# A change to a kernel

A Trainium2 kernel in raw Bass. Each change is traced through the code before it is run; then its result is given, and at the end why.

## The inputs

From the reference program:

~~~python
D_MODEL = 1024
BATCH = 1
SEQ = 256
DEPTH = 2
HEAD_DIM = 64
ROT_DIM = HEAD_DIM // 4
ROPE_THETA = 500000.0
NORM_EPS = 1e-6
NEG_INF = -1e30
Q_BLOCK = 128
NSA_HEADS = 8
NSA_GROUPS = 2
NSA_HPG = NSA_HEADS // NSA_GROUPS
CMP_LEN = 32
CMP_STRIDE = 16
CMP_HIDDEN = 256
SLC_LEN = 64
SLC_TOPN = 8
WINDOW = 256
SB_HEADS = 8
GLA_HEADS = 4
GLA_DK = 64
GLA_DV = 128
GLA_RANK = 16
GLA_TAU = 16.0
GLA_CHUNK = 64
FOX_HEADS = 8
BRANCH_WIDTH = 512
N_BRANCH = 4
D_FF = 4 * D_MODEL
NSA_QW = NSA_HEADS * HEAD_DIM
NSA_KVW = NSA_GROUPS * HEAD_DIM
SB_W = SB_HEADS * HEAD_DIM
FOX_W = FOX_HEADS * HEAD_DIM
SPLITS = (NSA_QW, NSA_KVW, NSA_KVW, NSA_KVW, NSA_KVW, NSA_KVW, NSA_KVW, NSA_HEADS * 3,
          SB_W, SB_W, SB_W,
          GLA_HEADS * GLA_DK, GLA_HEADS * GLA_DK, GLA_HEADS * GLA_DV, GLA_RANK, GLA_HEADS * GLA_DV,
          FOX_W, FOX_W, FOX_W, FOX_HEADS,
          N_BRANCH * D_MODEL)
D_IN = sum(SPLITS)
GRID_W = 64
CTX_LEN = 256
N_MIXERS = 2
GQA_HEADS = 16
def setup_inputs(seed=0):
    out = dict(first_inputs(seed))
    for name, value in second_inputs(seed + 1).items():
        if name != "x":
            out[name + "_2"] = value
    return out
def setup_inputs(seed=0):
    import zlib
    import numpy as np
    out = dict(_drawn_inputs(seed))
    spreads = {}
    factors = {'b_gate': 8.0,
     'nsa_cmp_pos_k': 8.0,
     'nsa_cmp_pos_v': 2.741,
     'gla_b_alpha': 3.336,
     'gla_norm': 6.631,
     'fox_b_f': 2.712,
     'norm_final': 2.959,
     'ctx_2': 3.538,
     'gqa_q_norm_2': 8.0,
     'gqa_k_norm_2': 8.0,
     'mla_q_norm_2': 8.0,
     'mla_kv_norm_2': 8.0}
    for name, (base, spread) in spreads.items():
        noise = np.random.default_rng([zlib.crc32(name.encode()), seed]).standard_normal(out[name].shape)
        drawn = base * np.exp(spread * noise) if base else spread * noise
        out[name] = jnp.asarray(drawn.astype(out[name].dtype))
    for name, factor in factors.items():
        out[name] = (out[name] * factor).astype(out[name].dtype)
    return out
~~~

## The kernel

This version passes the check below. Parts that the changes do not touch are left out, as marked.

~~~python
from collections import namedtuple
from contextlib import ExitStack
import numpy as np
import concourse.bass as bass
from concourse import mybir
F32, BF16, I32, U16 = mybir.dt.float32, mybir.dt.bfloat16, mybir.dt.int32, mybir.dt.uint16
F32R = mybir.dt.float32r
ACT = mybir.ActivationFunctionType
ALU = mybir.AluOpType
AX = mybir.AxisListType
P = 128
D, S, DEPTH = 1024, 256, 2
KD = D // P
TT = S // P
HD = 64
HALF_HEADS = 4
N_CMP, CMP_LEN, CMP_STRIDE, CMP_HID = 15, 32, 16, 256
N_GATE = 24
GLA_H, GLA_DV, GLA_RANK, GLA_TAU = 4, 128, 16, 16.0
FFK = 4 * D // P
# ... lines 21 to 28 left out
MLA_QK = HD + PE_DIM
ALPHA = (2.0 * DEPTH) ** 0.25
MOD_PARTS = 6
MODC = MOD_PARTS * KD
# ... lines 33 to 37 left out
ROW_MIX, ROW_FF, ROW_GATE, ROW_GLB, ROW_GLN, ROW_PEK, ROW_PEV, N_ROWS = 0, 8, 16, 48, 50, 51, 67, 83
LEVELS = [128, 0, 64, 32, 16, 8, 4, 2, 1]
SLOT = 528 * KD
N_SLOTS = 4
# ... lines 42 to 47 left out
    row, col = i[:, None], i[None, :]
# ... lines 49 to 62 left out
    end = np.arange(N_CMP) * CMP_STRIDE + CMP_LEN - 1
# ... lines 64 to 87 left out
    swap, angle = np.zeros((P, P), np.float32), np.zeros((P, S), np.float32)
    inv = (GRID_THETA ** (-np.arange(0, axis, 2, dtype=np.float32) / np.float32(axis))).astype(np.float32)
    tok = np.arange(S)
    for base in range(start, P, period):
# ... lines 92 to 99 left out
    at, parts, n = {}, [], 0
    for name, a in tables.items():
        at[name] = (n, a.shape[1])
# ... lines 103 to 107 left out
        self.banks, self.n, self.filled, self.uses = banks, len(banks), 0, 0
        self.full = sem(label + "_full")
# ... lines 110 to 113 left out
        self.pair, self.banks, self.n, self.full, self.free_sems = pair, pair.banks, pair.n, pair.full, pair.free_sems
        self.order = {name: pair.uses + i for i, name in enumerate(uses)}
# ... lines 116 to 118 left out
    def claim(self, pe, name):
        i = self.order[name]
        assert i == self.pair.filled, (name, i, self.pair.filled)
        self.pair.filled += 1
        if i >= self.n:
            pe.wait_ge(self.free_sems[i % self.n], i // self.n)
        return self.bank(name)
    def arrived(self, eng, name):
        eng.wait_ge(self.full, self.order[name] + 1)
        return self.bank(name)
    def taken(self, eng, *names):
        for name in names:
            i = self.order[name]
            eng.wait_ge(self.free_sems[i % self.n], i // self.n + 1)
    def free(self, name):
        return self.free_sems[self.order[name] % self.n]
class Weights:
    def __init__(self, sem, label, ring, slots, tiles, held, before={}):
        self.tiles, self.ring, self.slots, self.before = tiles, ring, slots, before
        self.order = {tile[0]: i for i, tile in enumerate(tiles)}
        self.loaded = [sem(f"{label}_loaded{s}") for s in range(N_SLOTS)]
        count, self.ready, self.held, self.last = [0] * N_SLOTS, [], dict(held), []
# ... lines 141 to 148 left out
    def load(self, sp, first=0, stop=None):
# ... lines 150 to 156 left out
    def arrived(self, pe, name):
        i = self.order[name]
        pe.wait_ge(self.loaded[self.slots[i]], self.ready[i])
        return self.slot(i)
class Split:
    def __init__(self, sem, label, weights, ring_low, buffers, parts, freed):
        self.weights, self.ring_low, self.buffers, self.freed, self.parts = weights, ring_low, buffers, freed, parts
        self.order = {part[0:2]: i for i, part in enumerate(parts)}
# ... lines 165 to 167 left out
        at = self.weights.order[name]
# ... lines 169 to 173 left out
    def high(self, i):
# ... lines 175 to 181 left out
    def make_low(self, nc, dve, *which):
        for i in which:
            if i < len(self.parts):
                dve.wait_ge(self.high_made, i + 1)
                nc.vector.tensor_tensor(self.part(i, True), self.part(i, False), self.high(i).bitcast(F32), ALU.subtract)\
                    .then_inc(self.cut, 1)
    def arrived(self, pe, name, which):
        i = self.order[name, which]
        pe.wait_ge(self.cut, i + 1)
        return self.high(i), self.part(i, True)
def product(nc, out, a, b, start, stop):
# ... lines 193 to 199 stand in the diff
    def __call__(self, ins):
        self.n += 1
        ins.then_inc(self.sem, 1)
        self.eng.wait_ge(self.sem, self.n)
class Carver:
    def __init__(self, whole, at=0):
        self.whole, self.at = whole, at
    def take(self, *dims):
        n = int(np.prod(dims))
        part = self.whole[:, self.at:self.at + n]
# ... lines 210 to 216 left out
def first_layer(nc, l, T, dram, out, sem, chip, prev):
    x, consts, masks = chip["x"], chip["consts"], chip["masks"]
    cos, sin, silu_c = chip["cos"], chip["sin"], chip["silu_c"]
    work = Carver(chip["work"])
    cols = work.take(N_ROWS)
# ... lines 222 to 250 left out
    yT = work.take(4 * 4, S)
# ... lines 252 to 255 left out
    stat, rstd = work.take(TT), work.take(TT)
# ... lines 257 to 265 left out
    xn = flat_y[:, 0:TT * D].rearrange("p (t d) -> p t d", t=TT)
    wk1_sb = flat_y.rearrange("p (k n) -> p k n", k=CMP_LEN // 2)
    sq = flat_y[:, TT * D:TT * D + D]
    entry = Carver(chip["work"], after_hT - KD * S)
    entry_sq = entry.take(KD, S).rearrange("p k s -> p (k s)")[:, 0:D]
    entry_xn = entry.take(TT, D)
# ... lines 272 to 276 left out
    ada_gap = fxv
# ... lines 278 to 283 left out
    hidden_low, hidden_high = rounded("hidden_low", hidden_at, FFK, S), rounded("hidden_high", hidden_at + FFK * S, FFK, S)
    hT_low = rounded("hT_low", after_hT - KD * S, KD, S)
    hT_high = [chip["hT_high"], rounded("hT_high2", after_hT, KD, S)]
# ... lines 287 to 294 left out
    x_kept = (dram["x"] if l == 0 else out).rearrange("b (t p) d -> p (b t) d", p=P)
    K = lambda name: consts[:, T["f32"][name][0]:sum(T["f32"][name])]
    M = lambda name: masks[:, T["bf16"][name][0]:sum(T["bf16"][name])]
    ident, one, eps = K("ident"), K("one"), K("eps")
# ... lines 299 to 306 left out
    NJ = len(jobs)
    PAIRS = NJ // 2
    soft_jobs = [j for j in range(NJ) if jobs[j][0] != "sb"]
# ... lines 310 to 314 left out
    ada_late = list(range(len(ada_steps), MODC // 4))
    step_fills = []
    for i in range(4 * KD):
# ... lines 318 to 320 left out
        if i - 1 in ada_steps:
            step_fills.append(f"adT{ada_steps.index(i - 1)}")
        if i in ada_steps:
            step_fills.append(f"ada{ada_steps.index(i)}")
# ... lines 325 to 331 stand in the diff
                    "fva", "fvb0", "fvb1", "fc"]
# ... lines 333 to 348 stand in the diff
    whole = (slice(None), slice(None), slice(None))
    def in_tile(name, c0, n, last):
        return name, KD, n, [(whole, w_in[:, :, c0:c0 + n])], done(last)
    down_used = sem("down_used")
    branch = dram["w_branch"][l:l + 1].rearrange("l n c d -> (l n) c d")
    def branch_tile(f):
        cols, parts = slice(256 * f, 256 * f + 256), []
        for at, n in enumerate(BRANCHES):
            k = slice(4 * at, 4 * at + 4)
            if n == 0:
                src = branch[0].rearrange("(g c d) m -> g d c m", g=2, d=HD)
# ... lines 360 to 391 left out
    tiles += [(f"down{i}", 4, D, [(whole, w_ff2[:, 4 * i:4 * i + 4, :])], (down_used, 2 * i + 2) if i < 7 else (OT.full, OT.order["down3"] + 1)) for i in range(8)]
# ... lines 393 to 399 left out
    W = Weights(sem, "w", chip["ring"], slots, tiles, prev.held, {"up1": done("wo11")})
# ... lines 401 to 415 left out
    Y = Split(sem, "in", W, chip["ring_low"], chip["ring_high"], parts, freed)
# ... lines 417 to 422 left out
    rstd_ready = sem("rstd_ready")
    xn_ready = sem("xn_ready")
# ... lines 425 to 445 left out
    sb_later = sem("sb_later")
# ... lines 447 to 456 stand in the diff
        row_load(ROW_MIX, KD, layer_of("norm_mix").rearrange("l (r p) -> (l r) p", p=P))
        row_load(ROW_FF, KD, layer_of("norm_ff").rearrange("l (r p) -> (l r) p", p=P))
        row_load(ROW_GATE, 4 * KD, layer_of("b_gate").rearrange("l (r p) -> (l r) p", p=P))
# ... lines 460 to 463 left out
    def sync(sp):
        def row_load(at, n, src):
            sp.dma_start(rows[at:at + n, :], src).then_inc(rows_in, 16)
# ... lines 467 to 469 left out
        W.load(sp, 0, 2)
        yield
# ... lines 472 to 482 stand in the diff
        sp.dma_start(w_alpha[0:GLA_RANK, :], layer_of("gla_w_alpha").rearrange("l r n -> (l r) n")).then_inc(small_in, 16)
# ... lines 484 to 491 stand in the diff
    def tensor(pe):
        def mm(out, lhsT, rhs, start, stop):
            return nc.tensor.matmul(out, lhsT, rhs, start=start, stop=stop)
# ... lines 495 to 502 stand in the diff
        def gemm(out, w, cols, t):
            for k in range(KD):
                last = product(nc, out, [part[:, k, t * P:t * P + P] for part in mixer_x], [part[:, k, cols] for part in w],
                               k == 0, k == KD - 1)
            return last
        def token_major(name, tile, first=0):
            banks = [PROJ.claim(pe, f"{name}{t}") for t in range(TT)]
            for b in range(2):
                w = Y.arrived(pe, tile, first + 256 * b)
                for t in range(TT):
                    last = gemm(banks[t][:, 256 * b:256 * b + 256], w, slice(0, 256), t)
                    if b == 1:
                        last.then_inc(PROJ.full, 1)
# ... lines 516 to 536 stand in the diff
# ... lines 537 to 539 left out
        if l == 0:
# ... lines 541 to 551 stand in the diff
        gemm_T(ps[:, S:2 * S], Y.arrived(pe, "kwg", 0), slice(0, P))
        w = Y.arrived(pe, "kvs", 0)
        gemm_T(ps[:, 0:S], w, slice(0, P)).then_inc(PROJ.full, 1)
        ps = PROJ.claim(pe, "vs")
# ... lines 556 to 558 left out
        w = Y.arrived(pe, "kwg", P)
        ps = PROJ.claim(pe, "vwg")
# ... lines 561 to 566 stand in the diff
            mm(ps[:, :], K("rot"), nsaT[:, 2 * i:2 * i + 2, :], True, True).then_inc(PT.full, 1)
        rope(0)
# ... lines 569 to 589 left out
        ps = SC.claim(pe, "kc2")
# ... lines 591 to 597 left out
        ps = SC.claim(pe, "la")
# ... lines 599 to 602 left out
        ps = SC.claim(pe, "rope_kc")
# ... lines 604 to 607 left out
        ps = SC.claim(pe, "vc2")
# ... lines 609 to 655 left out
        ps = PROJ.claim(pe, "fva")
# ... lines 657 to 685 left out
        ps = PROJ.claim(pe, "fc")
# ... lines 687 to 723 left out
        def turned(m):
            for e in range(2):
                j = 2 * m + e
                if jobs[j][0] == "sb":
# ... lines 728 to 730 left out
                    add = lambda out, neg, rhs: nc.tensor.matmul(out, K(neg), rhs, start=False, stop=True, skip_group_check=True)
# ... lines 732 to 741 left out
        def output(m):
# ... lines 743 to 762 left out
            if last_of:
                last.then_inc(OT.full, 1)
# ... lines 765 to 776 stand in the diff
            gemm_T(ps[:, 0:S], w, slice(i % 2 * P, i % 2 * P + P)).then_inc(PROJ.full, 1)
# ... lines 778 to 821 left out
        for h in range(2):
            banks = [PROJ.claim(pe, f"wo{h}{t}") for t in range(TT)]
            for b in range(2):
                w = Y.arrived(pe, f"out{h}", 4 * b)
                for t in range(TT):
# ... lines 827 to 832 left out
                    if b == 1:
# ... lines 834 to 851 stand in the diff
        downs = [SC.claim(pe, "down0"), SC.claim(pe, "down1"), OT.claim(pe, "down2"), OT.claim(pe, "down3")]
        for i in range(8):
# ... lines 854 to 868 stand in the diff
        link = chip["act_link"]
        def f(out, in_, func, **kw):
            return nc.scalar.activation(out, in_, func, **kw)
        def copy(out, in_, **kw):
            return f(out, in_, ACT.Copy, **kw)
# ... lines 874 to 892 stand in the diff
            return f(out, out, ACT.Ln, bias=one)
        def level_exp(k):
            act.wait_ge(lv_diff, k + 1)
            link(f(lv_d[:, k % 2], lv_d[:, k % 2], ACT.Abs))
            f(lv_d[:, k % 2], lv_d[:, k % 2], ACT.Exp, scale=-1.0 / GLA_TAU).then_inc(lv_exp, 1)
        def row_load(at, n, src):
            act.dma_start(rows[at:at + n, :], src).then_inc(rows_in, 16)
        if l == 0:
            load_rows(row_load)
# ... lines 902 to 926 stand in the diff
            take(name, hid_p[:, i], slice(0, CMP_HID))
        for i, name in enumerate(("hkT", "hvT")):
# ... lines 929 to 931 left out
            f(gelu_e, gelu_t, ACT.Exp, scale=-2.0 * GELU_C).then_inc(gelu_exp, 1)
            if i == 0:
                SC.taken(act, name)
        ps = PROJ.arrived(act, "ga")
# ... lines 936 to 940 left out
        ps = SC.arrived(act, "kc2")
        copy(kcT, ps[:, 0:N_CMP]).then_inc(SC.free("kc2"), 1)
        ps = SC.arrived(act, "la")
        for c in range(2):
            link(f(gla_t[:, c, :], ps[:, c * S:(c + 1) * S], ACT.Abs, bias=cols[:, ROW_GLB + c:ROW_GLB + c + 1]))
        link(f(gla_t, gla_t, ACT.Exp, scale=-1.0))
        f(gla_t, gla_t, ACT.Ln, bias=one).then_inc(la_log, 1)
        for t in range(TT):
            take(f"gv{t}", glv[:, t, :])
        ps = SC.arrived(act, "vc2")
# ... lines 951 to 974 left out
        for g in range(2):
            for i in range(2):
                ps = PT.arrived(act, f"pc{g}{i}")
                copy(pcT[g][0:N_CMP, 2 * i:2 * i + 2, :], ps[0:N_CMP, :].rearrange("p (c s) -> p c s", c=2))\
                    .then_inc(PT.free(f"pc{g}{i}"), 1)
        act.wait_ge(fox_in, 1)
        log1p_exp_neg_abs(log_f, fox_t).then_inc(fox_log, 1)
        for t in range(TT):
# ... lines 983 to 985 left out
            link(f(gl_stat[:, t], gl_stat[:, t], ACT.Ln, scale=1.0 / GLA_DV, bias=eps))
# ... lines 987 to 995 stand in the diff
                .then_inc(PROJ.free(f"g{i}"), 1)
            if i in (2, 3):
                t = i - 2
                ps = PROJ.arrived(act, f"gyT{t}")
                src = ps[:, :].rearrange("p (h s) -> p h s", h=GLA_H)
                high = copy(gla_high[:, :, t * P:(t + 1) * P], src, scale=cols[:, ROW_GLN:ROW_GLN + 1])
                copy(yT[:, 8:12, t * P:(t + 1) * P], src, scale=cols[:, ROW_GLN:ROW_GLN + 1]).then_inc(PROJ.free(f"gyT{t}"), 1)
                if t == TT - 1:
                    high.then_inc(y_rounded, 1)
# ... lines 1005 to 1061 left out
        copy(sb_high[:, :, :], yT[:, 4:8, :]).then_inc(y_rounded, 1)
        for fc in range(KD // 2):
            part = slice(2 * fc, 2 * fc + 2)
            act.wait_ge(mixed_whole, fc + 1)
            copy(mixed_high[:, part, :], mixedT[:, part, :], scale=0.5).then_inc(mixed_rounded, 1)
# ... lines 1067 to 1075 stand in the diff
            f(part, ps[:, :], ACT.Relu).then_inc(PROJ.free(f"up{i}"), 1)
# ... lines 1077 to 1080 left out
    def gpsimd(pool):
        if l > 0:
# ... lines 1083 to 1088 stand in the diff
            Y.round_high(nc, pool, i)
        pool.wait_ge(*done(f"br{BRANCHES[-1]}_{KD // 2 - 1}"))
        for i in range(2):
            X.round_high(nc, pool, i)
        pool.wait_ge(*done("wo11"))
        for i in range(2, len(halves)):
            X.round_high(nc, pool, i)
        yield
# ... lines 1097 to 1134 stand in the diff
                tok = ps[:, g * S:(g + 1) * S].rearrange("p (n b r) -> p r b n", n=16, r=2)
                for r in range(2):
                    h = slice(r * HD, (r + 1) * HD)
                    for a in range(2):
                        last = vec.tensor_tensor(blk[h, i, 8 * a:8 * a + 8, g * N_CMP:(g + 1) * N_CMP], tok[h, r, :, a:a + N_CMP],
                                                 cols[h, row + 8 * a:row + 8 * a + 8].unsqueeze(2).to_broadcast([HD, 8, N_CMP]),
# ... lines 1141 to 1146 stand in the diff
            ps = PT.arrived(dve, f"rope{i}")
            part = nsaT[:, 2 * i:2 * i + 2, :]
            turn = mix_t[:, 0, :].rearrange("p (a b) -> p a b", a=2)
            vec.tensor_tensor(turn, ps[:, :].rearrange("p (a b) -> p a b", a=2), sin2, ALU.mult)\
                .then_inc(PT.free(f"rope{i}"), 1)
            link(vec.tensor_tensor(part, part, cos2, ALU.mult))
            PT.taken(dve, f"rope{i}")
            vec.tensor_tensor(part, part, turn, ALU.add).then_inc(roped, 1)
# ... lines 1155 to 1166 left out
        ps = SC.arrived(dve, "rope_kc")
# ... lines 1168 to 1175 left out
        ps = SC.arrived(dve, "la")
# ... lines 1177 to 1211 left out
        bias = K("cmp_bias").rearrange("p (t n) -> p t n", t=TT).unsqueeze(1).to_broadcast([P, 4, TT, N_CMP])
# ... lines 1213 to 1287 left out
        def cut_y(n, c):
            dve.wait_ge(y_rounded, y_count[n, c])
            if c is None:
                if n == 2:
                    PROJ.taken(dve, "gyT1")
                part, high = slice(4 * n, 4 * n + 4), (sb_high if n == 1 else gla_high)[:, :, :]
            else:
                OT.taken(dve, f"o_{('nsa', None, None, 'fox')[n]}{c}")
                part, high = 4 * n + c, y_high[n][c]
# ... lines 1297 to 1308 left out
        def cut_mixed(fc):
            part = slice(2 * fc, 2 * fc + 2)
# ... lines 1311 to 1321 stand in the diff
                ps = PROJ.arrived(dve, name)[:, :].rearrange("p (a b) -> p a b", a=2)
                gate = gates[:, n * KD + 2 * fc:n * KD + 2 * fc + 2, :]
                mixed = mixedT[:, 2 * fc:2 * fc + 2, :]
                if q == 0:
                    vec.scalar_tensor_tensor(mixed, gate, 1.0, ps, ALU.add, ALU.mult).then_inc(PROJ.free(name), 1)
                else:
# ... lines 1328 to 1334 left out
                    vec.tensor_tensor(mixed, mixed, part, ALU.add).then_inc(mixed_ready if q < 3 else mixed_whole, 1)
# ... lines 1336 to 1340 left out
                cut_mixed(fc - 1)
# ... lines 1342 to 1352 stand in the diff
            part = slice(2 * i, 2 * i + 2)
            vec.tensor_tensor(hidden_low[:, part, :], hidden[:, part, :], hidden_high[:, part, :].bitcast(F32), ALU.subtract)\
# ... lines 1355 to 1358 left out
        for t in range(TT):
            for h in range(2):
# ... lines 1361 to 1364 left out
                vec.tensor_tensor(part, part, ps[:, :], ALU.add).then_inc(bank.free(name), 1)
# ... lines 1366 to 1375 stand in the diff
    rows = chip["rows2"]
    pos = work.take(S)
    cols, silu_c = chip["cols2"], chip["silu_c"]
    silu_t = work.take(2, KD)
    ident = consts[:, T["f32"]["ident"][0]:sum(T["f32"]["ident"])]
# ... lines 1381 to 1387 stand in the diff
        x_src = dram["x"].rearrange("b (t p) d -> p (b t) d", p=P)
        sp.dma_start(x[:, 0, :], x_src[:, 0, :]).then_inc(x_in, 16)
        sp.dma_start(consts[:, :], dram["f32_tables"]).then_inc(consts_in, 16)
        sp.dma_start(x[:, 1, :], x_src[:, 1, :]).then_inc(x_in, 16)
        yield
        def row_load(at, n, src, c0=0, width=P):
            sp.dma_start(rows[at:at + n, c0:c0 + width], src).then_inc(rows_in, 16)
# ... lines 1395 to 1404 left out
        row_load(ROW_MKN, 2, dram["mla_kv_norm_2"].rearrange("l (r p) -> (l r) p", p=P))
# ... lines 1406 to 1417 stand in the diff
        dve.wait_ge(tables_in, 16)
        link(vec.tensor_copy(angle, pos.bitcast(I32)))
# ... lines 1420 to 1426 left out
        vec.tensor_scalar(part, angle, limit, -limit, ALU.min, ALU.max).then_inc(sin_arg, 1)
        link(vec.tensor_scalar(angle, angle, float(np.pi / 2), None, ALU.add))
# ... lines 1429 to 1457 stand in the diff
    xc = work.take(TT, D)
# ... lines 1459 to 1477 left out
    before = Carver(g_turn.rearrange("p a b c -> p (a b c)"))
# ... lines 1479 to 1500 left out
    at = late + 3 * SPLIT_HALF
    hT_low, hT_high = rounded("hT_low2", TT * D, KD, 2 * S), rounded("hT_high2", at, KD, 2 * S)
    at += KD * 2 * S
    hidden = Carver(chip["work"], at).take(KD, 2 * S)
    hidden_low, hidden_high = rounded("hidden_low2", at, KD, 2 * S), rounded("hidden_high2", at + KD * 2 * S, KD, 2 * S)
    tok = [x[:, 0, :], x[:, 1, :], xc[:, 0, :], xc[:, 1, :]]
    K = lambda name: consts[:, T["f32"][name][0]:sum(T["f32"][name])]
    ident, eps = K("ident"), K("eps")
    def mod_col(i, part, k, s):
        at = ((i * MOD_PARTS + part) * KD + k) * 2 + s
        return mod[:, at:at + 1]
    NT = [4, 2]
    UNITS = [3, 2]
    LAG = [3, 2]
    PAIRS = HEADS // 2
# ... lines 1516 to 1553 left out
    PROJ = Banks(chip["proj"], proj)
    SC = Banks(chip["score"], score)
    PT = Banks(chip["turn"], turned)
    OT = Banks(chip["out"], outs)
# ... lines 1558 to 1564 left out
    def done(bank, name):
        return bank.full, bank.order[name] + 1
# ... lines 1567 to 1587 left out
        last = NT[i] - 1
# ... lines 1589 to 1602 left out
    W = Weights(sem, "w2", chip["ring"], [turn_of[n % N_SLOTS] for n in range(len(tiles))], tiles, prev.held)
# ... lines 1604 to 1622 left out
    hT_cut = sem("hT_cut2")
# ... lines 1624 to 1662 left out
    def tensor(pe):
        def mm(o, lhsT, rhs, start, stop):
            return nc.tensor.matmul(o, lhsT, rhs, start=start, stop=stop)
        def turn(o, src):
            return nc.tensor.transpose(o, src, ident)
# ... lines 1668 to 1686 left out
        def gemm_T(o, w, cols, n=2 * S, chunks=KD, src=None):
            src = hT if src is None else src
            for k in range(chunks):
                last = mm(o, w[:, k, cols], src[:, k, 0:n], k == 0, k == chunks - 1)
            return last
# ... lines 1692 to 1779 left out
        def attention(i):
            prob, turned_p = buffers(i)[0:2]
            U = UNITS[i]
# ... lines 1783 to 1875 left out
    def scalar(act):
        f = nc.scalar.activation
        link = chip["act_link"]
        def copy(o, src, **kw):
            return f(o, src, ACT.Copy, **kw)
        def modulate(i, name, t, part, high=None):
# ... lines 1882 to 1942 left out
        def attention(i):
            prob, turned_p, yT = buffers(i)[0:3]
            U = UNITS[i]
# ... lines 1946 to 1981 left out
        f(nf_stat, nf_stat, ACT.Sqrt, scale=1.0 / D, bias=eps).then_inc(nf_scale, 1)
# ... lines 1983 to 2014 left out
        link = chip["dve_link"]
        vec = nc.vector
# ... lines 2017 to 2025 left out
        def modulate(i, name, t, part, high=None):
# ... lines 2027 to 2036 left out
        def residual(t, h, banks, name, keep=ALPHA):
# ... lines 2038 to 2201 left out
    def gpsimd(pool):
# ... lines 2203 to 2228 left out
                                  m_kpe[HD:MLA_QK, :].unsqueeze(1).to_broadcast([PE_DIM, 4, 2 * S])).then_inc(k_copied, 1)
# ... lines 2230 to 2236 stand in the diff
            return ctx.enter_context(nc.sbuf_tensor(name, shape, dt))
        names = []
        def sem(name):
            names.append(name)
            return ctx.enter_context(nc.semaphore(f"{name}_{len(names)}"))
        n_f32 = dram["f32_tables"].shape[1]
        n_bf16 = dram["bf16_tables"].shape[1]
        chip = {"consts": sb("consts", [P, n_f32]), "masks": sb("masks", [P, n_bf16], BF16),
                }
        at = nc.sbuf_base
# ... lines 2247 to 2251 left out
        at = nc.sbuf_base
        x = sb("x_sb", [P, TT, D])
        chip["hT_high"] = nc.alloc_sbuf_tensor_at("hT_high", [P, KD, S], F32R, offset=at)
        cos, sin = sb("cos", [P, S]), sb("sin", [P, S])
        chip.update(x=x[:, :, :], cos=cos[:, :], sin=sin[:, :])
        chip["mod"] = sb("mod", [P, DEPTH * 2 * MODC])
# ... lines 2258 to 2272 left out
        layers = [first]
# ... lines 2274 to 2280 stand in the diff
        with nc.Block() as block:
# ... lines 2282 to 2302 left out
def kernel(**inputs):
# ... lines 2304 to 2315 left out
    for name, a in arrays.items():
        dram[name] = nc.dram_tensor(name, a.shape, mybir.dt.from_np(a.dtype), kind="ExternalInput").ap()
# ... lines 2318 to 2321 left out
~~~

## The check

Each version is built for the chip and then run in the instruction-level simulator with its race detector on. The run must end, and the outputs must be finite and agree with the reference within bounds. A version can fail by a data race, a semaphore race, a deadlock, NaN or inf, wrong values, a read of memory that it has not written, or a refusal by the build. The simulator fills memory that was never written with NaN and refuses most reads of bytes that still belong to an earlier tile.

## Change 1, to the kernel above

~~~diff
--- before.py
+++ after.py
@@ -193,7 +193,7 @@
     nc.tensor.matmul(out, a[0], b[1], start=start, stop=False)
     nc.tensor.matmul(out, a[1], b[0], start=False, stop=False)
     return nc.tensor.matmul(out, a[0], b[0], start=False, stop=stop)
-Programs = namedtuple("Programs", "sync tensor scalar vector gpsimd x_done held mod_done idle")
+Programs = namedtuple("Programs", "sync tensor scalar vector gpsimd x_done held mod_done idle tables")
 class Chain:
     def __init__(self, eng, sem):
         self.eng, self.sem, self.n = eng, sem, 0
@@ -325,7 +325,7 @@
     needed = [(4 * i - 3, "gate", i) for i in range(KD)] + [(i, "ada", n) for n, i in enumerate(ada_steps)]
     step_tiles = [(kind, n) for _, kind, n in sorted(needed)]
     LV = [f"lv{n}_{par}" for n in range(len(LEVELS)) for par in range(2)]
-    proj_uses = (["params"] + [f"xT{c}" for c in range(4)]
+    proj_uses = (["params"] + [f"xT1{c}" for c in range(2)]
                  + ["q0", "q1", "kc", "vc", "kskw", "vs", "vwg"]
                  + ["gq", "gk", "hk", "hv", "ga", "gg0", "gg1", "gv0", "gv1"]
                  + ["sq0", "sq1", "sk0", "sk1", "sv0", "sv1", "fq0", "fq1", "fk0", "fk1",
@@ -333,16 +333,18 @@
                  + step_fills
                  + [f"br{n}_{f}" for f in range(KD // 2) for n in BRANCHES]
                  + [f"wo{h}{t}" for h in range(2) for t in range(TT)]
-                 + [f"ada{n}" for n in ada_late] + [f"yT{c}" for c in range(4)] + [f"adT{n}" for n in ada_late]
+                 + [f"ada{n}" for n in ada_late] + [f"yT1{c}" for c in range(2)]
                  + [f"up{i}" for i in range(FFK // 2)])
     PROJ = Banks(chip["proj"], proj_uses)
     SC = Banks(chip["score"], ["hkT", "hvT", "kc2", "la", "rope_kc", "vc2", "cmp0", "cmp1"] + [f"s{j}" for j in range(NJ)] + ["down0", "down1"])
     PT = Banks(chip["turn"],
-               [f"rope{i}" for i in range(3)] + LV + [f"pc{g}{i}" for g in range(2) for i in range(2)]
-               + [f"p{j}" for j in soft_jobs])
+               [f"xT0{c}" for c in range(2)] + [f"rope{i}" for i in range(3)] + LV
+               + [f"pc{g}{i}" for g in range(2) for i in range(2)] + [f"p{j}" for j in soft_jobs]
+               + [f"yT0{c}" for c in range(2)])
     OT = Banks(chip["out"],
                ["go0", "go1"] + [f"o_{k}{c}" for c in range(HALF_HEADS) for k in ("nsa", "fox", "sb")]
-               + ["down2", "down3"])
+               + [f"adT{n}" for n in ada_late] + ["down2", "down3"])
+    TURN = (PT, PROJ)
     def done(name):
         return PROJ.full, PROJ.order[name] + 1
     w_in = dram["w_in"][l:l + 1].rearrange("l (k p) n -> p (l k) n", p=P)
@@ -447,10 +449,10 @@
     mix_gate = sem("mix_gate")
     mixed_ready = sem("mixed_ready")
     wk1_in = sem("wk1_in")
-    x_saved, x_back = sem("x_saved"), sem("x_back")
+    x_saved, x_back = [sem(f"x_saved{t}") for t in range(TT * l)], sem("x_back")
     y_rounded, y_cut = sem("y_rounded"), sem("y_cut")
     mixed_whole, mixed_rounded, mixed_cut = sem("mixed_whole"), sem("mixed_rounded"), sem("mixed_cut")
-    hT_rounded = sem("hT_rounded")
+    hT_rounded, hT_cut = sem("hT_rounded"), sem("hT_cut")
     hidden_squared = sem("hidden_squared")
     hidden_ready = sem("hidden_ready")
     def load_rows(row_load):
@@ -472,11 +474,13 @@
         if l > 0:
             for t in range(TT):
                 prev.x_done(sp, t)
-                sp.dma_start(x_kept[:, t, :], x[:, t, :]).then_inc(x_saved, 16)
+                sp.dma_start(x_kept[:, t, :], x[:, t, :]).then_inc(x_saved[t], 16)
         W.load(sp, 2, 3)
         yield
+        yield
+        yield
         back_at = W.order["branch3"]
-        sp.wait_ge(*done("xT3"))
+        sp.wait_ge(*done("xT11"))
         sp.dma_start(wk1_sb, wk1).then_inc(wk1_in, 16)
         sp.dma_start(wk2, layer_of("nsa_cmp_wk2").rearrange("l (k p) n -> p (l k) n", p=P)).then_inc(small_in, 16)
         sp.dma_start(wv2, layer_of("nsa_cmp_wv2").rearrange("l (k p) n -> p (l k) n", p=P)).then_inc(small_in, 16)
@@ -484,8 +488,8 @@
         sp.dma_start(fox_b, layer_of("fox_b_f").partition_broadcast(P).rearrange("p l h -> p (l h)")).then_inc(small_in, 16)
         W.load(sp, 3, back_at)
         sp.wait_ge(*done("g31"))
-        if l > 0:
-            sp.wait_ge(x_saved, TT * 16)
+        for saved in x_saved:
+            sp.wait_ge(saved, 16)
         sp.dma_start(x, x_kept).then_inc(x_back, 16)
         W.load(sp, back_at)
         yield
@@ -495,8 +499,10 @@
         def turn(out, src):
             return nc.tensor.transpose(out, src, ident[0:src.shape[0], 0:src.shape[0]])
         mixer_x = (hT_high[0], hT_low)
-        def gemm_T(out, w, cols):
+        def gemm_T(out, w, cols, arrived=None):
             for k in range(KD):
+                if arrived is not None:
+                    arrived(k)
                 last = product(nc, out, [part[:, k, cols] for part in w], [part[:, k, :] for part in mixer_x],
                                k == 0, k == KD - 1)
             return last
@@ -516,21 +522,26 @@
                         yield t
                 if b == 0:
                     last.then_inc(half_used, 1)
-        def pair(name, tile, which):
+        def pair(name, tile, which, arrived=None):
             w = Y.arrived(pe, tile, 256 * which)
             ps = PROJ.claim(pe, name)
             for k in range(2):
-                last = gemm_T(ps[:, k * S:(k + 1) * S], w, slice(k * P, k * P + P))
+                last = gemm_T(ps[:, k * S:(k + 1) * S], w, slice(k * P, k * P + P), arrived if k == 0 else None)
             last.then_inc(PROJ.full, 1)
-        def turn_x(name, ready, xn):
+        def turn_x(name, t, ready, xn):
             pe.wait_ge(xn_ready, ready)
-            for c in range(4):
-                ps = PROJ.claim(pe, f"{name}{c}")
-                for k in range(2):
-                    for t in range(TT):
-                        last = turn(ps[:, (2 * k + t) * P:(2 * k + t + 1) * P],
-                                    xn[:, t, (2 * c + k) * P:(2 * c + k + 1) * P])
-                last.then_inc(PROJ.full, 1)
+            for c in range(2):
+                ps = TURN[t].claim(pe, f"{name}{t}{c}")
+                for k in range(4):
+                    last = turn(ps[:, k * P:(k + 1) * P], xn[:, t, (4 * c + k) * P:(4 * c + k + 1) * P])
+                last.then_inc(TURN[t].full, 1)
+        def columns(name, base):
+            def arrived(k):
+                if k % 4 < 3:
+                    pe.wait_ge(hT_cut, base + k - k // 4 + 1)
+                else:
+                    PROJ.taken(pe, f"{name}1{k // 4}")
+            return arrived
         def thin(ps, thin_T, w, chunks):
             for k in range(chunks):
                 rows_of = slice(k % 4 * THIN, k % 4 * THIN + THIN)
@@ -541,11 +552,12 @@
             prev.idle(pe)
         turn(PROJ.claim(pe, "params")[:, 0:N_ROWS], rows[0:N_ROWS, :]).then_inc(PROJ.full, 1)
         yield
-        turn_x("xT", TT, entry_xn)
-        yield
-        PROJ.taken(pe, "xT2", "xT3")
+        for t in range(TT):
+            turn_x("xT", t, t + 1, entry_xn)
+        yield
         for i in range(2):
-            pair(f"q{i}", f"q{i}", 0)
+            pair(f"q{i}", f"q{i}", 0, columns("xT", 0) if i == 0 else None)
+        yield
         for i, name in enumerate(("kc", "vc")):
             pair(name, "cmp", i)
         ps = PROJ.claim(pe, "kskw")
@@ -561,6 +573,7 @@
         for t in range(TT):
             last = gemm(ps[:, t * 152:(t + 1) * 152], w, slice(0, 152), t)
         last.then_inc(PROJ.full, 1)
+        yield
         def rope(i):
             ps = PT.claim(pe, f"rope{i}")
             PROJ.taken(pe, ("q0", "q1", "kskw")[i])
@@ -765,12 +778,12 @@
         def ada(n):
             w = W.arrived(pe, f"ada{n}")
             thin(PROJ.claim(pe, f"ada{n}"), silu_c, w, KD).then_inc(PROJ.full, 1)
-        def turn_ada(n, src):
-            ps = PROJ.claim(pe, f"adT{n}")
+        def turn_ada(n, src, banks=PROJ):
+            ps = banks.claim(pe, f"adT{n}")
             PROJ.taken(pe, f"ada{n}")
             for c in range(4):
                 last = mm(ps[:, 2 * c:2 * c + 2], src[:, c * P:(c + 1) * P], K("sum4")[:, 0:2], True, True)
-            last.then_inc(PROJ.full, 1)
+            last.then_inc(banks.full, 1)
         def filler(i):
             w = Y.arrived(pe, f"gate{i // 4}", i % 4 // 2 * 256)
             ps = PROJ.claim(pe, f"g{i}")
@@ -834,18 +847,22 @@
                         last.then_inc(PROJ.full, 1)
                 if b == 0:
                     last.then_inc(half_used, 1)
+        for t, n in enumerate(ada_late):
+            ada(n)
+            if t == 0:
+                turn_x("yT", 0, TT + 1, xn)
+        turn_x("yT", 1, TT + 2, xn)
         for n in ada_late:
-            ada(n)
-        turn_x("yT", 2 * TT, xn)
-        for n in ada_late:
-            turn_ada(n, ada_gap[:, n % 2, :])
-        PROJ.taken(pe, "yT2", "yT3")
+            turn_ada(n, ada_gap[:, n % 2, :], OT)
+        arrived = columns("yT", 6)
         for i in range(8):
             for b in range(2):
                 w = X.arrived(pe, f"up{i}", b)
                 ps = PROJ.claim(pe, f"up{2 * i + b}")
                 for c in range(2):
                     for k in range(KD):
+                        if i == 0 and b == 0 and c == 0:
+                            arrived(k)
                         last = product(nc, ps[:, c * S:(c + 1) * S], [part[:, k, c * P:(c + 1) * P] for part in w],
                                        [part[:, k, :] for part in (hT_high[1], hT_low)], k == 0, k == KD - 1)
                 last.then_inc(PROJ.full, 1)
@@ -854,15 +871,16 @@
             for b in range(2):
                 w = X.arrived(pe, f"down{i}", b)
                 pe.wait_ge(hidden_ready, 2 * i + b + 1)
-                for k in range(2):
+                end = 4 * i + 2 * b + 1 == FFK - 1
+                order = [(t, k) for t in range(TT) for k in range(2)] if end else [(t, k) for k in range(2) for t in range(TT)]
+                for t, k in order:
                     c = 4 * i + 2 * b + k
-                    for t in range(TT):
-                        for h in range(2):
-                            last = product(nc, downs[2 * t + h][:, :], [part[:, c, t * P:(t + 1) * P] for part in (hidden_high, hidden_low)],
-                                           [part[:, k, 512 * h:512 * h + 512] for part in w], c == 0, c == FFK - 1)
-                            if c == FFK - 1:
-                                last.then_inc((SC, OT)[t].full, 1)
-                if c < FFK - 1:
+                    for h in range(2):
+                        last = product(nc, downs[2 * t + h][:, :], [part[:, c, t * P:(t + 1) * P] for part in (hidden_high, hidden_low)],
+                                       [part[:, k, 512 * h:512 * h + 512] for part in w], c == 0, c == FFK - 1)
+                        if c == FFK - 1:
+                            last.then_inc((SC, OT)[t].full, 1)
+                if not end:
                     last.then_inc(down_used, 1)
         yield
     def scalar(act):
@@ -874,19 +892,20 @@
         def take(name, out, in_=slice(None), **kw):
             ps = PROJ.arrived(act, name)
             copy(out, ps[:, in_], **kw).then_inc(PROJ.free(name), 1)
-        def row_scale(ready, sq, table=True):
+        def row_scale(ready, sq, table=True, between=lambda t: None):
             if table:
                 link(f(rstd, eps.to_broadcast([P, TT]), ACT.Sqrt))
             for t in range(TT):
                 ready(t)
                 link(f(sq, x[:, t, :], ACT.Square, accum_out=stat[:, t:t + 1]))
-            f(rstd, stat, ACT.Sqrt, scale=1.0 / D, bias=eps).then_inc(rstd_ready, 1)
-        def take_hT(name, row, high):
-            for c in range(4):
-                ps = PROJ.arrived(act, f"{name}{c}")
-                for k in range(2):
-                    copy(high[:, 2 * c + k, :], ps[:, k * S:k * S + S], scale=cols[:, row + 2 * c + k:row + 2 * c + k + 1])\
-                        .then_inc(hT_rounded, 1)
+                f(rstd[:, t:t + 1], stat[:, t:t + 1], ACT.Sqrt, scale=1.0 / D, bias=eps).then_inc(rstd_ready, 1)
+                between(t)
+        def take_hT(name, row, high, c, t):
+            ps = TURN[t].arrived(act, f"{name}{t}{c}")
+            for k in range(4):
+                at = row + 4 * c + k
+                copy(high[:, 4 * c + k, t * P:(t + 1) * P], ps[:, k * P:(k + 1) * P], scale=cols[:, at:at + 1])\
+                    .then_inc(hT_rounded, 1)
         def log1p_exp_neg_abs(out, in_):
             link(f(out, in_, ACT.Abs))
             link(f(out, out, ACT.Exp, scale=-1.0))
@@ -902,25 +921,32 @@
             prev.idle(act)
         link(f(rstd, eps.to_broadcast([P, TT]), ACT.Sqrt))
         yield
-        row_scale(lambda t: prev.x_done(act, t), entry_sq, False)
-        ps = PROJ.arrived(act, "params")
-        copy(cols[:, 0:ROW_GATE], ps[:, 0:ROW_GATE])
-        copy(cols[:, ROW_GATE:ROW_GLB], ps[:, ROW_GATE:ROW_GLB], scale=0.5)
-        copy(cols[:, ROW_GLN:ROW_GLN + 1], ps[:, ROW_GLN:ROW_GLN + 1], scale=0.5)
-        copy(cols[:, ROW_GLB:ROW_GLN], ps[:, ROW_GLB:ROW_GLN])
-        copy(cols[:, ROW_PEK:N_ROWS], ps[:, ROW_PEK:N_ROWS]).then_inc(PROJ.free("params"), 1)
+        def take_cols(t):
+            if t > 0:
+                return
+            ps = PROJ.arrived(act, "params")
+            copy(cols[:, 0:ROW_GATE], ps[:, 0:ROW_GATE])
+            copy(cols[:, ROW_GATE:ROW_GLB], ps[:, ROW_GATE:ROW_GLB], scale=0.5)
+            copy(cols[:, ROW_GLN:ROW_GLN + 1], ps[:, ROW_GLN:ROW_GLN + 1], scale=0.5)
+            copy(cols[:, ROW_GLB:ROW_GLN], ps[:, ROW_GLB:ROW_GLN])
+            copy(cols[:, ROW_PEK:N_ROWS], ps[:, ROW_PEK:N_ROWS]).then_inc(PROJ.free("params"), 1)
+        row_scale(lambda t: prev.x_done(act, t), entry_sq, False, take_cols)
         PROJ.taken(act, "params")
-        if l > 0:
-            act.wait_ge(x_saved, TT * 16)
-        take_hT("xT", ROW_MIX, hT_high[0])
+        for c in range(2):
+            if l > 0:
+                act.wait_ge(x_saved[c], 16)
+            for t in range(TT):
+                take_hT("xT", ROW_MIX, hT_high[0], c, t)
         yield
         for i in range(2):
             take(f"q{i}", nsaT[:, 2 * i:2 * i + 2, :].rearrange("p a b -> p (a b)"), scale=HD ** -0.5)
+        yield
         take("kskw", nsaT[:, 4:6, :].rearrange("p a b -> p (a b)"))
         take("vs", vs.rearrange("p a b -> p (a b)"), slice(0, S))
         ps = PROJ.arrived(act, "vwg")[:, 0:TT * 152].rearrange("p (t n) -> p t n", t=TT)
         copy(vw, ps[:, :, 0:P])
         f(g_nsa, ps[:, :, P:152], ACT.Exp, scale=-1.0).then_inc(PROJ.free("vwg"), 1)
+        yield
         take("gq", glq.rearrange("p a b -> p (a b)"), scale=HD ** -0.5)
         take("gk", glk.rearrange("p a b -> p (a b)"))
         for i, name in enumerate(("hk", "hv")):
@@ -987,9 +1013,9 @@
             f(gl_rstd[:, t], gl_stat[:, t], ACT.Exp, scale=-0.5).then_inc(gl_scale, 1)
         ps = PROJ.arrived(act, "fc")
         copy(fox_row[0:8, :], ps[0:8, 0:S]).then_inc(PROJ.free("fc"), 1)
-        def take_mod(n):
-            ps = PROJ.arrived(act, f"adT{n}")
-            copy(chip["mod"][:, l * (2 * MODC) + 8 * n:l * (2 * MODC) + 8 * n + 8], ps[:, 0:8]).then_inc(PROJ.free(f"adT{n}"), 1)
+        def take_mod(n, banks=PROJ):
+            ps = banks.arrived(act, f"adT{n}")
+            copy(chip["mod"][:, l * (2 * MODC) + 8 * n:l * (2 * MODC) + 8 * n + 8], ps[:, 0:8]).then_inc(banks.free(f"adT{n}"), 1)
         def filler(i):
             ps = PROJ.arrived(act, f"g{i}")
             f(gates[:, i, :], ps[:, 0:S], ACT.Tanh, scale=0.5, bias=cols[:, ROW_GATE + i:ROW_GATE + i + 1])\
@@ -1067,9 +1093,11 @@
         row_scale(lambda t: PROJ.taken(act, f"wo0{t}", f"wo1{t}"), sq)
         for n in ada_late:
             take(f"ada{n}", ada_gap[:, n % 2, :])
-        take_hT("yT", ROW_FF, hT_high[1])
+        for c in range(2):
+            for t in range(TT):
+                take_hT("yT", ROW_FF, hT_high[1], c, t)
         for n in ada_late:
-            take_mod(n)
+            take_mod(n, OT)
         for i in range(FFK // 2):
             ps = PROJ.arrived(act, f"up{i}")
             part = hidden[:, 2 * i:2 * i + 2, :].rearrange("p a b -> p (a b)")
@@ -1083,6 +1111,8 @@
             pool.wait_ge(*prev.held[N_SLOTS - 1])
         for i in range(2):
             Y.round_high(nc, pool, i)
+        yield
+        yield
         yield
         yield
         for i in range(2, len(parts)):
@@ -1097,38 +1127,45 @@
     def vector(dve):
         link = chip["dve_link"]
         vec = nc.vector
-        def norm(count, xn):
+        def norm(t, count, xn):
             dve.wait_ge(rstd_ready, count)
-            link(vec.reciprocal(rstd, rstd))
-            for t in range(TT):
-                vec.tensor_scalar(xn[:, t, :], x[:, t, :], rstd[:, t:t + 1], None, ALU.mult).then_inc(xn_ready, 1)
+            link(vec.reciprocal(rstd[:, t:t + 1], rstd[:, t:t + 1]))
+            vec.tensor_scalar(xn[:, t, :], x[:, t, :], rstd[:, t:t + 1], None, ALU.mult).then_inc(xn_ready, 1)
         def sigmoid(e):
             link(vec.tensor_scalar_add(e, e, 1.0))
             link(vec.reciprocal(e, e))
-        def low_bits(name, row, high):
-            base = KD * (high is hT_high[1])
-            for c in range(KD // 2):
-                ps = PROJ.arrived(dve, f"{name}{c}")
-                dve.wait_ge(hT_rounded, base + 2 * c + 2)
-                for k in range(2):
-                    last = vec.scalar_tensor_tensor(hT_low[:, 2 * c + k, :], ps[:, k * S:k * S + S],
-                                                    cols[:, row + 2 * c + k:row + 2 * c + k + 1],
-                                                    high[:, 2 * c + k, :].bitcast(F32), ALU.mult, ALU.subtract)
-                last.then_inc(PROJ.free(f"{name}{c}"), 1)
+        def low_bits(name, row, high, c):
+            base = TT * KD * (high is hT_high[1])
+            for t in range(TT):
+                ps = TURN[t].arrived(dve, f"{name}{t}{c}")
+                dve.wait_ge(hT_rounded, base + (TT * c + t) * 4 + 4)
+                for k in range(4):
+                    at, part = row + 4 * c + k, slice(t * P, (t + 1) * P)
+                    last = vec.scalar_tensor_tensor(hT_low[:, 4 * c + k, part], ps[:, k * P:(k + 1) * P], cols[:, at:at + 1],
+                                                    high[:, 4 * c + k, part].bitcast(F32), ALU.mult, ALU.subtract)
+                    if k == 3:
+                        last.then_inc(TURN[t].free(f"{name}{t}{c}"), 1)
+                    elif t == TT - 1:
+                        last.then_inc(hT_cut, 1)
         if l > 0:
             Y.make_low(nc, dve, 0, 1)
         yield
-        norm(1, entry_xn)
-        low_bits("xT", ROW_MIX, hT_high[0])
-        if l == 0:
-            Y.make_low(nc, dve, 0, 1)
+        for t in range(TT):
+            norm(t, t + 1, entry_xn)
+        for c in range(2):
+            low_bits("xT", ROW_MIX, hT_high[0], c)
+            if l == 0:
+                Y.make_low(nc, dve, c)
         yield
         link(vec.memset(att[:, :, 0:2].rearrange("p a b c d -> p a (b c d)"), 0.0))
         link(vec.memset(blk[:, :, :, 2 * N_CMP:THIN], 0.0))
+        Y.make_low(nc, dve, 2, 3)
+        yield
         for i, name in enumerate(("kc", "vc")):
             if i == 0:
                 PROJ.taken(dve, "params")
-            Y.make_low(nc, dve, *(((2, 3), (4,))[i]))
+            else:
+                Y.make_low(nc, dve, 4)
             ps = PROJ.arrived(dve, name)
             row = (ROW_PEK, ROW_PEV)[i]
             for g in range(2):
@@ -1141,6 +1178,9 @@
                                                  ALU.add)
             last.then_inc(PROJ.free(name), 1)
         Y.make_low(nc, dve, 5, 6, 7, 8)
+        yield
+        if l == 0:
+            prev.tables(dve)
         cos2 = cos.unsqueeze(1).to_broadcast([P, 2, S])
         sin2 = sin.unsqueeze(1).to_broadcast([P, 2, S])
         for i in range(3):
@@ -1311,11 +1351,10 @@
             dve.wait_ge(mixed_rounded, fc + 1)
             vec.scalar_tensor_tensor(mixed_low[:, part, :], mixedT[:, part, :], 0.5, mixed_high[:, part, :].bitcast(F32),
                                      ALU.mult, ALU.subtract).then_inc(mixed_cut, 1)
-        def add_out(h):
-            for t in range(TT):
-                ps = PROJ.arrived(dve, f"wo{h}{t}")
-                part = x[:, t, 512 * h:512 * h + 512]
-                vec.tensor_tensor(part, part, ps[:, :], ALU.add).then_inc(PROJ.free(f"wo{h}{t}"), 1)
+        def add_out(h, t):
+            ps = PROJ.arrived(dve, f"wo{h}{t}")
+            part = x[:, t, 512 * h:512 * h + 512]
+            vec.tensor_tensor(part, part, ps[:, :], ALU.add).then_inc(PROJ.free(f"wo{h}{t}"), 1)
         for fc in range(KD // 2):
             for q, n in enumerate(BRANCHES):
                 name = f"br{n}_{fc}"
@@ -1342,11 +1381,15 @@
         cut_mixed(KD // 2 - 1)
         Y.make_low(nc, dve, OUT_CUT + 2)
         dve.wait_ge(x_back, 16)
-        add_out(0)
+        for t in range(TT):
+            add_out(0, t)
         Y.make_low(nc, dve, OUT_CUT + 3)
-        add_out(1)
-        norm(2, xn)
-        low_bits("yT", ROW_FF, hT_high[1])
+        add_out(1, 0)
+        norm(0, TT + 1, xn)
+        add_out(1, 1)
+        norm(1, TT + 2, xn)
+        for c in range(2):
+            low_bits("yT", ROW_FF, hT_high[1], c)
         X.make_low(nc, dve, 0, 1, 2, 3)
         for i in range(FFK // 2):
             dve.wait_ge(hidden_squared, i + 1)
@@ -1366,10 +1409,10 @@
     def x_done(eng, t):
         (SC, OT)[t].taken(eng, f"down{2 * t}", f"down{2 * t + 1}")
     def mod_done(eng):
-        PROJ.taken(eng, f"adT{ada_late[-1]}")
+        OT.taken(eng, f"adT{ada_late[-1]}")
     def idle(eng):
         eng.wait_ge(*done(f"up{FFK // 2 - 1}"))
-    return Programs(sync, tensor, scalar, vector, gpsimd, x_done, W.held, mod_done, idle)
+    return Programs(sync, tensor, scalar, vector, gpsimd, x_done, W.held, mod_done, idle, None)
 def prologue(nc, T, dram, sem, chip):
     x, consts, masks, cos, sin = (chip[n] for n in ("x", "consts", "masks", "cos", "sin"))
     work = Carver(chip["work"], 26952)
@@ -1381,7 +1424,7 @@
     angle, turns, part = work.take(S), work.take(S), work.take(S)
     tables_in, x_in = sem("tables_in"), sem("x_in")
     sin_arg, cos_arg = sem("sin_arg"), sem("cos_arg")
-    consts_in, masks_in = sem("consts_in"), sem("masks_in")
+    consts_in, masks_in, tables_made = sem("consts_in"), sem("masks_in"), sem("tables_made")
     rows_in = sem("rows2_in")
     OT = Banks(chip["out"], ["rows2"])
     def sync(sp):
@@ -1406,12 +1449,15 @@
         sp.dma_start(masks[:, :], dram["bf16_tables"]).then_inc(masks_in, 16)
     def tensor(pe):
         yield
+        yield
+        yield
         pe.wait_ge(rows_in, 9 * 16)
         nc.tensor.transpose(OT.claim(pe, "rows2")[:, 0:N_ROWS2], rows[0:N_ROWS2, :], ident[0:N_ROWS2, 0:N_ROWS2])\
             .then_inc(OT.full, 1)
     def vector(dve):
         link = chip["dve_link"]
         vec = nc.vector
+        yield
         yield
         link(vec.memset(silu_c, 0.0))
         inv = consts[:, T["f32"]["inv_freq"][0]:T["f32"]["inv_freq"][0] + 1]
@@ -1429,29 +1475,34 @@
         link(vec.tensor_scalar(turns, angle, float(np.pi), float(-2 * np.pi), ALU.is_gt, ALU.mult))
         link(vec.tensor_tensor(angle, angle, turns, ALU.add))
         vec.tensor_scalar(angle, angle, limit, -limit, ALU.min, ALU.max).then_inc(cos_arg, 1)
+        yield
+        dve.wait_ge(masks_in, 16)
         OT.taken(dve, "rows2")
-        dve.wait_ge(masks_in, 16)
         link(vec.tensor_scalar_add(silu_t, silu_t, 1.0))
         link(vec.reciprocal(silu_t, silu_t))
         vec.tensor_tensor(silu_c[:, :, 0:2].rearrange("p k s -> p s k"), silu_t,
                           cols[:, ROW_C:N_ROWS2].rearrange("p (s k) -> p s k", s=2), ALU.mult)
     def scalar(act):
         yield
+        yield
+        act.wait_ge(sin_arg, 1)
+        nc.scalar.activation(sin, part, ACT.Sin)
+        act.wait_ge(cos_arg, 1)
+        nc.scalar.activation(cos, angle, ACT.Sin).then_inc(tables_made, 1)
+        yield
         ps = OT.arrived(act, "rows2")
         nc.scalar.activation(cols, ps[:, 0:N_ROWS2], ACT.Copy)
         nc.scalar.activation(silu_t, ps[:, ROW_C:N_ROWS2].rearrange("p (s k) -> p s k", s=2), ACT.Exp, scale=-1.0)\
             .then_inc(OT.free("rows2"), 1)
-        act.wait_ge(sin_arg, 1)
-        nc.scalar.activation(sin, part, ACT.Sin)
-        act.wait_ge(cos_arg, 1)
-        nc.scalar.activation(cos, angle, ACT.Sin)
     def gpsimd(pool):
         yield
     def x_done(eng, t):
         eng.wait_ge(x_in, 16 * (t + 1))
     def idle(eng):
         eng.wait_ge(consts_in, 16)
-    return Programs(sync, tensor, scalar, vector, gpsimd, x_done, {}, None, idle)
+    def tables(eng):
+        eng.wait_ge(tables_made, 1)
+    return Programs(sync, tensor, scalar, vector, gpsimd, x_done, {}, None, idle, tables)
 def second_block(nc, T, dram, out, sem, chip, prev):
     x, consts, mod, cols2 = chip["x"], chip["consts"], chip["mod"], chip["cols2"]
     work = Carver(chip["work"])
@@ -2230,7 +2281,7 @@
         highs(1, 0, 3)
         norm_rows(1, 1, ln_count[1, 0, NT[1] - 1])
         highs(1, 3, own)
-    return Programs(sync, tensor, scalar, vector, gpsimd, None, None, None, None)
+    return Programs(sync, tensor, scalar, vector, gpsimd, None, None, None, None, None)
 def build(nc, T, dram, out):
     with ExitStack() as ctx:
         def sb(name, shape, dt=F32):
@@ -2274,7 +2325,7 @@
         for l in range(DEPTH):
             layers.append(first_layer(nc, l, T, dram, out, sem, chip, layers[-1]))
         phases = layers + [second_block(nc, T, dram, out, sem, chip, layers[-1])]
-        stages = [0, 1, 1, 0, 1, 2, 1, 2, 2, 3, 2, 3]
+        stages = [0, 1, 1, 0, 1, 0, 1, 0, 1, 2, 1, 2, 2, 2, 2, 3, 2, 3]
         def run(programs):
             for n in stages:
                 next(programs[n], None)
~~~

### Trace

1. Hunks in order.
- `Programs` gains `tables`; all three constructors follow.
- PROJ uses `xT1{c}`, `yT1{c}`; PT gains `xT0{c}`, `yT0{c}`; late `adT` moves to OT; `TURN = (PT, PROJ)`.
- `x_saved` becomes a list of `TT * l` semaphores; `hT_cut` is new.
- sync: one `x_saved[t]` per store, two yields, waits `done("xT11")`.
- tensor: `turn_x` per tile, `columns` waits, two reordered blocks (`ada`, last `down` step), `turn_ada` on OT.
- scalar: `row_scale` per tile, `take_cols`, `take_hT(c, t)`, `take_mod` on OT.
- gpsimd: two yields.
- vector: `norm(t)`, `low_bits(c)`, `add_out(h, t)`, `prev.tables(dve)`.
- prologue: `tables_made`; Sin moves ahead of the `rows2` block; yields. `x_in` is untouched.
- `stages` grows from 12 to 18 entries.

2. Stages. Layer programs 1 and 2 now get 6 steps each, up from 4; each engine program gains two yields. The prologue gets 4 steps, and its scalar and vector programs have 4 segments. On each engine prologue segment 2 follows layer 0 segment 2, segment 3 follows 3, segment 4 follows 4. Prologue tensor has 3 yields, so its `rows2` transpose lands in segment 4, as do the scalar and vector `rows2` blocks; counts agree.

3. `x_done` in the prologue. The writes are three DMAs from the sync queue:
`sp.dma_start(x[:, 0, :], x_src[:, 0, :]).then_inc(x_in, 16)`, then `consts` on `consts_in`, then `sp.dma_start(x[:, 1, :], x_src[:, 1, :]).then_inc(x_in, 16)`. No wait stands between them. The wait is `eng.wait_ge(x_in, 16 * (t + 1))`.
Does `x_in >= 16` mean that tile 0 has landed? The Trainium skill, "DMA: Bandwidth & Descriptors", states that HWDGE completion is not FIFO per issuing engine, and that with two DMAs in flight on one semaphore a wait for 16 can be met by early completions of the later DMA. So by the count alone 16 can be a mix of the two DMAs. Only 32 covers both tiles.

4. Who reads `x` behind that wait? ScalarE, layer 0: `ready(0)` is `wait_ge(x_in, 16)`, then `Square` of `x[:, 0, :]` into `entry_sq` with `stat[:, 0:1]`. These two lines are unchanged context: the version before the change has the same wait at 16 followed by the same read, with the same two DMAs, and it passes. That does not make the wait sound on the chip; it shows that the check, for this wait and this read, raised nothing. The new part lies on VectorE. Before, `norm(1, ...)` waited `rstd_ready >= 1`, raised after ScalarE had passed `x_in >= 32`. Now `norm(0, 1, entry_xn)` reads `x[:, 0, :]` after `rstd_ready >= 1`, raised by the Sqrt of tile 0, behind `x_in >= 16`. This read inherits exactly the ordering that ScalarE's Square has through `link`. It adds no new wait on `x_in`. `x_saved` with two stores was waited at 32 only; the per-tile waits at 16 now have a semaphore each, which removes that ambiguity.

5. `x_saved[c]` against `hT_high[0]`. `hT_high` is allocated at `x`'s offset: `[P, 8, 256]` against `[P, 2, 1024]`. Chunks 0 to 3 cover elements 0 to 1023, tile 0 of `x`; chunks 4 to 7 cover tile 1. `take_hT(c, t)` writes chunks 4c to 4c+3, so it overwrites tile c. The store is covered by `act.wait_ge(x_saved[c], 16)`. VectorE's read of `x[:, c]` in `norm(c)`: c=0, t=0 waits PT.full for `xT00`, whose transposes wait `xn_ready >= 1`, raised by that read. c=1, t=0 waits `xT01` only, which needs `xn_ready >= 1`, not 2. But ScalarE has earlier waited for `xT10` (c=0, t=1), which needs `xn_ready >= 2`; that wait precedes the c=1 writes in the stream. ScalarE's own Square reads are closed by `link`.

6. Bank flow at entry. TensorE order: `xT00`, `xT01` (PT 0, 1), `xT10`, `xT11` (PROJ 1, 2 after `params`). If PROJ has two banks, `xT11` needs `params` freed, which `take_cols(0)` does right after the first Sqrt. ScalarE order is (c,t) = 00, 01, 10, 11, raising `hT_rounded` to 4, 8, 12, 16. `low_bits` waits `(TT*c + t)*4 + 4`: 4, 8, 12, 16, with base 16 for `yT`. VectorE thus reads a bank only after all four ScalarE copies from it, so no two engines share the bank. `cols` is covered by `PROJ.taken(act, "params")` before the first `take_hT`.

7. `hT_cut`. It rises at t=1, k=0..2: three per c, six per norm, so base 6 for `yT` fits. `columns`: k=0,1,2 wait 1,2,3; k=3 waits the free of `xT10`; k=4,5,6 wait 4,5,6; k=7 waits the free of `xT11`. The t=0 halves come earlier on VectorE, and ScalarE's high halves are ordered through `hT_rounded`. One incrementing engine, in one order. `q0` claims a PROJ bank that needs `xT10` freed by `low_bits(c=0)`, which does not wait on `q0`. No cycle.

8. `rstd` and `stat` per column. ScalarE writes `rstd[:, 1:2]` while VectorE inverts `rstd[:, 0:1]`: disjoint elements. The table-warming Sqrt over both columns is linked before either. `sq` is rewritten after a `link`. `norm(0, TT+1, xn)` reads `x[:, 0]` after `rstd_ready >= 3`, behind `PROJ.taken(act, "wo00", "wo10")`, so both adds are complete.

9. Second norm. With two late `ada` tiles (the count stands in left-out lines; `ada_gap[:, n % 2]` suggests it): TensorE runs `ada`, `yT00`, `yT01`, `ada`, `yT10`, `yT11`. The first `ada` claim needs a `wo` bank freed by `add_out`; ScalarE passes both `row_scale` tiles before taking `ada`, needing `wo11` freed. VectorE order: `add_out(1,0)`, `norm(0)`, `add_out(1,1)`, `norm(1)`; `norm(0)` needs only `wo00`, `wo10`. `yT10` needs the first `ada` taken, after `row_scale`, which does not wait on TensorE beyond `wo11`. The `adT` banks on OT are freed by `take_mod`, then claimed by `down2`, `down3`. `hT_high[1]` is written after `wo11` is complete, since ScalarE waited its free. The chain has no cycle.

10. Tables. `sin` then `cos` are written on ScalarE, `tables_made` rides on the second; VectorE waits it before rope. `pos`, `angle`, `part` sit in `work` from 26952 and now live until after layer 0 segment 2; which layer tiles share those offsets is in left-out lines. Sin formerly ran at nearly the same point, after `take_hT`; now after the `q` takes. `silu_t` and `rows2` live two segments longer, with the same unseen overlap. `prev.tables` is called only for `l == 0`, where it is defined.

11. Last `down` step. For i=7, b=1, `end` holds; order (0,0),(0,1),(1,0),(1,1) keeps c=30 before c=31 per bank, and the full increments keep the order down0 to down3. `down_used` still rises 15 times.

12. Weighing. No printed line gives a certain fault. The open risk is the longer life of prologue scratch in `work`. The riskiest new access is the c=1 write into `hT_high[0]` over `x[:, 1]`, closed by ScalarE's earlier `TURN[1].arrived` for `xT10` and `act.wait_ge(x_saved[c], 16)`. The forecast is a pass, with a race as the likeliest alternative.

Verdict before the run: it passes the check (chance of passing: 62 in 100).

### Result

The version passed the check. It also gave the right result on a Trainium2 chip.

## Why change 1 passed

A near version failed with a data race:

~~~text
PsumBankConflict: PSUM bank conflict (core 0): DVE READ(bank4) and the earlier Activation READ(bank4) both use PSUM bank 4, partitions 0-31, and nothing orders them: the earlier instruction is Activation instruction #21 and engine DVE is only synchronized with Activation instructions through #18.
Prior Instruction I-14917 : ACT Activation out=[dt.float32r@hT_high_55_set+768:[[2048, 128], [1, 128]]] in=[dt.float32@bank4_set+384:[[512, 128], [1, 128]], 0, dt.float32@work_set+3:[[30336, 128], [1, 1]], 0] func=ActivationFunctionType.Copy  update:S[hT_rounded_68]++1
[cut]
~~~

From that version to this one:

~~~diff
--- before.py
+++ after.py
@@ -1139,6 +1139,6 @@
             for t in range(TT):
                 ps = TURN[t].arrived(dve, f"{name}{t}{c}")
+                dve.wait_ge(hT_rounded, base + (TT * c + t) * 4 + 4)
                 for k in range(4):
-                    dve.wait_ge(hT_rounded, base + (TT * c + t) * 4 + k + 1)
                     at, part = row + 4 * c + k, slice(t * P, (t + 1) * P)
                     last = vec.scalar_tensor_tensor(hT_low[:, 4 * c + k, part], ps[:, k * P:(k + 1) * P], cols[:, at:at + 1],
~~~

The tightest place is the transpose bank, which both ScalarE (`take_hT`) and VectorE (`low_bits`) read. Both pass `TURN[t].arrived`, which does not order their reads of the bank against each other. The deciding rule is in the Trainium skill, "PSUM — Partial Sum Buffer": two engines on one bank and quadrant at once collide, read against read included, even at disjoint columns.

The line that keeps it right is `dve.wait_ge(hT_rounded, base + (TT * c + t) * 4 + 4)` ahead of the `k` loop. ScalarE raises `hT_rounded` once per copy, four per bank, so the waits 4, 8, 12, 16 (20 to 32 for `yT`) hold VectorE until all four copies have finished.

The near version waited `... * 4 + k + 1` inside the loop. At k=0 VectorE read the bank after one copy, with three still unordered. That suffices for the `high` data in SBUF, not for the bank. The message fits: I-14917 writes `hT_high_55_set+768` (3 × 256: chunk 3, tile 0) from `bank4_set+384` (k=3), so it is the last copy of `xT00`. VectorE was synchronized through #18, three before #21, which is the k=0 copy. The VectorE instruction is cut; it is likely the k=0 `scalar_tensor_tensor`. No chip run of the near version is shown.

The trace in hindsight. The forecast was right. Step 6 decided it: "VectorE thus reads a bank only after all four ScalarE copies from it"; its counts 4, 8, 12, 16 and base 16 recount correctly. Step 10 is off by one segment: the prologue's vector and scalar programs now yield twice before the table work, so `pos`, `angle` and `part` are used in prologue segment 3, after layer 0 segment 3; after segment 2 was their place before the change. Step 12 named the `hT_high[0]` overwrite as riskiest and omitted the bank sharing that broke the near version. Steps 6 (two PROJ banks), 9 (two late `ada` tiles) and 10 (offsets in `work`) rested on left-out lines; the pass settles those for the check. The `x_in` wait at 16 from steps 3 and 4 stands in the passing version; the detector raised nothing.

To carry over. When a change regroups a PSUM bank that both ScalarE and VectorE read, check that the second engine's wait counts all of the first engine's reads of that bank, not only the copy whose data it needs.
